# A change to a kernel

A Trainium2 kernel in raw Bass. Each change is traced through the code before it is run; then its result is given, and at the end why.

## The inputs

From the reference program:

~~~python
D_MODEL = 2048
BATCH = 1
SEQ = 256
DEPTH = 2
GRID_W = 64
CTX_LEN = 256
HD = 64
H_A = 8
D_A = H_A * HD
H_B = 12
HKV_B = 4
D_B = H_B * HD
KV_B = HKV_B * HD
H_C = 6
NOPE_C = 128
ROPE_DIM = 64
QK_C = NOPE_C + ROPE_DIM
V_C = 128
D_C = H_C * V_C
Q_LORA = 768
KV_LORA = 512
D_MIX = D_A + D_B + D_C
N_IN = 3 * D_A + D_B + 2 * KV_B + Q_LORA + KV_LORA + ROPE_DIM + D_MIX
NA_ROWS = 8
NA_COLS = 16
SW_WINDOW = 128
SW_BLOCK = 128
Q_BLOCK = 128
ROPE_BASE = 10000.0
ADA_SCALE = 0.5
EPS = 1e-6
NEG_INF = -1e30
DEPTH_2 = 1
N_META = 16
POOL_WIDTH = D_MODEL
POOL_WINDOWS = (2, 4, 8, 16)
N_POOL_GROUPS = len(POOL_WINDOWS)
POOL_GROUP = POOL_WIDTH // N_POOL_GROUPS
CONV_WIDTH = D_MODEL
CONV_K = 3
N_BRANCHES = 2
FFN_HIDDEN = ((8 * D_MODEL // 3 + 255) // 256) * 256
IN_PROJ_WIDTH = POOL_WIDTH + 3 * CONV_WIDTH + N_BRANCHES * D_MODEL
_drawn_inputs = setup_inputs
def setup_inputs(seed=0):
    out = dict(first_inputs(seed))
    for name, value in second_inputs(seed + 1).items():
        if name != "x":
            out[name + "_2"] = value
    return out
def setup_inputs(seed=0):
    import zlib
    import numpy as np
    out = dict(_drawn_inputs(seed))
    spreads = {}
    factors = {'norm_w': 8.0,
     'b_ada': 8.0,
     'qn_a': 8.0,
     'kn_a': 8.0,
     'rpb_a': 8.0,
     'qn_b': 8.0,
     'kn_b': 8.0,
     'sink_b': 8.0,
     'qa_norm': 8.0,
     'kva_norm': 8.0,
     'w_qb': 3.327,
     'qn_c': 8.0,
     'kn_c': 8.0,
     'norm_mix_g_2': 2.993,
     'b_gate_2': 8.0,
     'pool_scale_2': 47.021,
     'norm_ffn_g_2': 20.173,
     'norm_final_g_2': 7.772}
    for name, (base, spread) in spreads.items():
        noise = np.random.default_rng([zlib.crc32(name.encode()), seed]).standard_normal(out[name].shape)
        drawn = base * np.exp(spread * noise) if base else spread * noise
        out[name] = __import__('jax').numpy.asarray(drawn.astype(out[name].dtype))
    for name, factor in factors.items():
        out[name] = (out[name] * factor).astype(out[name].dtype)
    return out
~~~

## The kernel

This version passes the check below. Parts that the changes do not touch are left out, as marked.

~~~python
import concourse.bass as bass
import numpy as np
from concourse import mybir
F32 = mybir.dt.float32
F32R = mybir.dt.float32r
ALU = mybir.AluOpType
ACT = mybir.ActivationFunctionType
AXX = mybir.AxisListType.X
P = 128
D = 2048
DT = D // P
L = 256
DEPTH = 2
# ... lines 14 to 28 left out
CH = 1024
RAW = 4
RING = 3
LEAD = 2
# ... lines 33 to 35 left out
T_QN, T_KN, T_VC, T_QR, T_KVHI = 0, 6, 12, 18, 22
T_KR = (21, 26, 27)
T_AROW_C = 22
def table(fields):
    at, out = 0, {}
# ... lines 41 to 44 left out
CONST, NCONST = table([
    ("ident", P), ("band", 5 * P), ("cols", GRID_W), ("cos", 2 * HD), ("sin", 2 * HD), ("mean", 1), ("sum4", 2),
# ... lines 47 to 56 left out
    def up(self, *keys):
        self.n += self.step
        for k in keys:
            self.table[k if isinstance(k, tuple) else (k,)] = self.n
        return self.sem, self.step
    def at(self, *key):
        return self.sem, self.table[key] if Sig.known else 0
# ... lines 64 to 66 left out
    def then_inc(self, sem, step):
        return self
    def wait_ge(self, sem, n):
        return self
    def emit(self, *args, **kwargs):
        return self
    matmul = transpose = activation = tensor_tensor = tensor_scalar = scalar_tensor_tensor = emit
    tensor_copy = tensor_reduce = tensor_tensor_reduce = reciprocal = memset = dma_start = emit
class Group:
    def __init__(self, kind, layer, index, kt, width, cols, n, x, pieces, source, ready=None):
        self.kind, self.layer, self.index, self.kt, self.width, self.cols = kind, layer, index, kt, width, cols
# ... lines 78 to 84 stand in the diff
def layer_groups(l):
    qa, ka, va = 0, 512, 1024
    qb, kb, vb = 1536, 2304, 2560
    cq, ckv, kpe, z = 2816, 3584, 4096, 4160
    nq = L if l else 2 * L
# ... lines 90 to 96 left out
    for kind, cols, tt in (("ckv", cols_of(ckv, 512), tk), ("cq0", cols_of(cq, 512), tq),
                           ("cq1", cols_of(cq + 512, 256) + hb[8:], tq),
                           ("kvb", cols_of(kb, 256) + cols_of(vb, 256), tk), ("qb", hb[:8], tq),
                           ("ka", cols_of(ka, 512), tk), ("qa", cols_of(qa, 512), tq),
                           ("va", cols_of(va, 512), tk)):
        first.append(Group(kind, l, 0, DT, 512, cols, P * tt, "h", tt + 2, "w_in"))
    for i in range(3):
        c = [(h * QK_C + a, h * QK_C + a + HD) for h in (2 * i, 2 * i + 1) for a in range(0, QK_C, HD)]
        second.append(Group("wqb", l, i, 6, 384, c, nq, "cq", tq + 2, "w_qb", "cq" if i == 0 else None))
# ... lines 106 to 108 left out
    for i in range(4):
        third.append(Group("wout", l, i, DT, 512, [(512 * i, 512 * i + 512)], nq, "y", 4, "w_out",
# ... lines 111 to 138 left out
class Slot:
    def __init__(self, kind, layer, s, tile, stream, qt, streams):
        self.kind, self.layer, self.s, self.tile, self.stream, self.qt = kind, layer, s, tile, stream, qt
        self.nk = 256 if stream else 512
# ... lines 143 to 146 left out
def slots_of(kind, l):
    streams = 1 if l else 2
    out = []
    for t in range({"B": 6, "A": 4, "C": 3}[kind]):
# ... lines 151 to 154 left out
class Plan:
    def __init__(self):
        self.steps, self.splits, self.groups, self.loads = [], [], [], []
        self.pending, self.turn, self.owner = [], 0, {0: None, 4: None}
        self.queue, self.at = [], 0
# ... lines 160 to 169 left out
    def enqueue(self, groups):
        for g in groups:
            g.id, g.m0 = len(self.groups), len(self.queue)
            self.groups.append(g)
            self.queue += [(g, c) for c in range(g.nch)]
    def gemm(self, groups):
        for g in groups:
# ... lines 177 to 182 stand in the diff
            for c in range(g.nch):
                if g.ready in ("h", "hn_mix", "hn_ffn", "cq"):
                    upto = min(g.kt, 2 * c + 4)
                    for k in range(made, upto):
                        self.add("make", g, k)
                    made = upto
                if g.kind == "wqb" and (g.index == 1 or g.index == 2 and c == 0):
# ... lines 190 to 201 stand in the diff
        self.pending = []
    def ada(self, g, c):
        self.add("ada", g, c, len(self.loads))
        self.loads.append(("ada", g, c))
def make_plan():
    pl = Plan()
    every = []
    layers = [layer_groups(l) for l in range(DEPTH)]
# ... lines 210 to 224 left out
    for _ in range(LEAD):
# ... lines 226 to 230 left out
    def ada_some(n, upto):
        ada_turn()
        for _ in range(n):
            if nada[0] < upto * 8 and not full:
# ... lines 235 to 239 left out
    for l, (first, second, third) in enumerate(layers):
        upto = 20 if l == 0 else 24
        pl.add("layer", l)
# ... lines 243 to 245 left out
        pl.turn, pl.owner = 0, {0: None, 4: None}
        per = 2 if l == 0 else 1
        for kind in "BA":
            slots = slots_of(kind, l)
            for s in range(len(slots) + 4):
                pl.add("att", kind, l, slots, s)
                ada_some(per, upto)
        ada_some(-nada[0] % 8, upto)
# ... lines 254 to 259 left out
        pl.turn, pl.owner = 0, {0: None, 4: None}
        slots = slots_of("C", l)
        left = upto * 8 - nada[0]
        per = -(-left // len(slots)) + 1
        for s in range(len(slots) + 4):
            pl.add("att", "C", l, slots, s)
            ada_some(per, upto)
        while nada[0] < upto * 8:
            ada_some(8, upto)
# ... lines 269 to 283 left out
def build(nc, d):
    pl = make_plan()
# ... lines 286 to 291 left out
    a_ev, v_ev, p_ev, e_ev = sig("a_ev"), sig("v_ev"), sig("p_ev"), sig("e_ev")
    scored, turned, valued = sig("scored"), sig("turned"), sig("valued")
    maxed, normed, v_copied, a_copied, exped = (sig(n) for n in ("maxed", "normed", "v_copied", "a_copied", "exped"))
# ... lines 295 to 301 left out
    by_engine = {"PE": (used, ada_used, e_ev, scored, turned, valued), "AC": (hi, a_ev, a_copied, exped, y_hi),
                 "VE": (lo, v_ev, maxed, normed, v_copied, y_made, y_lo), "PO": (p_ev,)}
    place = [(nc.sbuf_base + 63) // 64 * 64]
    def region(nbytes):
        at = place[0]
        place[0] += (nbytes + 31) // 32 * 32
        assert place[0] <= nc.sbuf_usable_end, (place[0], nc.sbuf_usable_end)
        return at
    def sb(name, shape, dt, at):
        return nc.alloc_sbuf_tensor_at("sb_" + name, list(shape), dt, offset=at)
    def own(name, shape, dt=F32):
        return sb(name, shape, dt, region(4 * int(np.prod(shape[1:]))))
# ... lines 314 to 319 left out
    nsink = own("nsink", [P, 2 * H_B])
    stat = own("stat", [P, 4, 2, 4])
    ssq = own("ssq", [P, 8, 8])
    rq = own("rq", [P, 4, 4])
    sk = own("sk", [P, 4])
# ... lines 325 to 330 stand in the diff
    HB = 16 * TB
    HH = sb("hi", [P, DT, 512], F32R, block)
    HL = sb("lo", [P, DT, 512], F32R, block + HB)
    HF = sb("hi_f", [P, DT, 512], F32, block)
    LF = sb("lo_f", [P, DT, 512], F32, block + HB)
    bias = [sb(f"bias{t}", [P, 9, 256], F32, block + t * HB + 10 * TB) for t in range(2)]
    t_at = block + 2 * HB
    T = sb("T", [P, 32, 512], F32, t_at)
    TR = sb("T_r", [P, 32, 512], F32R, t_at)
    VB = sb("vb", [P, 4, 256], F32, t_at + T_VB * TB)
    VA = sb("va", [P, 4, 512], F32, t_at + T_VA * TB)
    VC = sb("vc", [P, 4, 768], F32, t_at + T_VC * TB)
    KP = sb("kp", [P, 4, HD], F32, t_at + 32 * TB)
    s_at = t_at + 32 * TB + 1024
    SC = sb("scr", [P, 12, 512], F32, s_at)
    PB = sb("p", [P, 2, 2, 512], F32, s_at)
    PT0 = sb("pt", [P, 2, 4, 256], F32, s_at + 4 * TB)
    PTC = sb("ptc", [P, 2, 2, 256], F32, s_at + 8 * TB)
    ZB = sb("zb", [P, 2, 512], F32, s_at + 10 * TB)
    NB = DT * N2 * 4
    PH = sb("pooled_hi", [P, DT, N2], F32R, block)
    PL = sb("pooled_lo", [P, DT, N2], F32R, block + NB)
    CHI = sb("conv_hi", [P, DT, N2], F32R, block + 2 * NB)
    CLO = sb("conv_lo", [P, DT, N2], F32R, block + 3 * NB)
    YA = sb("ya", [P, DT, N2], F32, block + 4 * NB)
    G4 = sb("g4", [P, 4, N2], F32, block + 5 * NB)
    FH = sb("ffn_hi", [P, FT, N2], F32R, block)
    FL = sb("ffn_lo", [P, FT, N2], F32R, block + FT * N2 * 4)
    hn_at = block + 2 * FT * N2 * 4
    NH = sb("hn_hi", [P, DT, N2], F32R, hn_at)
    NL = sb("hn_lo", [P, DT, N2], F32R, hn_at + NB)
# ... lines 362 to 364 left out
    RES = sb("res", [P, DT, N2], F32, res_at)
    T2 = sb("tmp2", [P, 8, N2 + 16], F32, block + 3 * NB)
    T3 = sb("tmp3", [P, 4, N2], F32, t3_at)
    T4 = sb("tmp4", [P, 4, N2], F32, hn_at)
    CV = sb("cv", [P, 4, N2 + 2], F32, block + 5 * NB)
    PS = nc.alloc_psum_tensor("ps", [P, 8, 512], F32)
    def C(name, rows=P):
# ... lines 372 to 376 left out
    ident = C("ident")
# ... lines 378 to 381 left out
    def mask_of(t, h):
        if t.stream:
            return zero256
        if t.kind == "A":
            return two(bias[t.qt][:, 2 * t.tile + h, :], (8 - 2 * t.tile - h) * 256)
        if t.kind == "B":
            return two(const[:, band0:band0 + 256], 384) if t.qt else const[:, band0 + 128:band0 + 640]
        return two(zero256, 0)
    x_of = {"h": (HH, HL, 0), "y": (HH, HL, 0), "cq": (HH[:, 10:16, :], HL[:, 10:16, :], 0),
# ... lines 391 to 396 stand in the diff
        if t.layer and t.tile % 2:
            return (LF if h else HF)[:, 0:4, 256:512]
        return PT0[:, h, :, :]
    def arow_of(g):
        if g < ADA_FIRST:
            return SC[:, 11, :]
        return T[:, T_AROW_C, :] if adaphase[g] == "C" else HF[:, 15, :]
# ... lines 404 to 411 left out
    drains = {"z": "a", "kpe": "a", "ckv": "av", "cq0": "av", "cq1": "av", "kvb": "av", "qb": "av", "ka": "av",
              "qa": "av", "va": "av", "wqb": "av", "wkvb": "av", "wout": "v", "u": "a", "gc": "a", "ya": "v", "v": "v",
# ... lines 414 to 436 left out
    def sync_engine(SP):
        SP.dma_start(param[:, :], d["param"]).then_inc(*param_in.up("in"))
        for n, what in enumerate(pl.loads):
            s = n % RAW
            if n >= RAW:
# ... lines 442 to 444 left out
                else:
                    SP.wait_ge(*lo.at(was[0].id, was[1]))
            width = CH
            if what[0] != "ada":
                g, c = what
                width = min(g.kpc, g.kt - c * g.kpc) * g.width
# ... lines 451 to 454 left out
    def tensor_engine(PE):
        def ada_chunk(g, c, n):
# ... lines 457 to 461 left out
            for j in range(2):
                k = 2 * c + j
                t = 32 * (k % 4)
                mm = PE.matmul(PS[t:t + 32, ada_bank(g), :], cond[:, k, :], raw[:, n % RAW, 512 * j:512 * j + 512],
                               start=k < 4, stop=k >= 12, tile_position=(0, t))
            mm.then_inc(*ada_used.up((g, c)))
        def ada_turn(g):
            PE.wait_ge(*a_ev.at("arow", g))
            for m in range(4):
                mm = PE.matmul(PS[:, ada_bank(g), 2 * m:2 * m + 2], arow_of(g)[:, m * P:(m + 1) * P], C("sum4"),
                               start=True, stop=True)
            mm.then_inc(*e_ev.up(("ada", g)))
        def mean(tag, buf, first, last, *keys):
            n, bank = squares_of(tag)[2:4]
            for t, a, w in token_tiles(n):
                mm = PE.matmul(PS[0:w, bank, t:t + 1], buf[:, a:a + w], C("mean"), start=first and t == 0, stop=last,
                               skip_group_check=True)
            mm.then_inc(*e_ev.up(*keys))
        def rstd_rows(tag):
            n, bank = squares_of(tag)[2:4]
            PE.wait_ge(*v_ev.at("recip", tag))
            for t, a, w in token_tiles(n):
                mm = PE.matmul(PS[:, bank, a:a + w], ssq[0:w, 0, t:t + 1].to_broadcast([w, P]), ident[0:w, 0:w],
                               start=True, stop=True)
            mm.then_inc(*e_ev.up(("rows", tag)))
        def ready(g, k):
            if g.ready == "h":
                PE.wait_ge(*v_ev.at("h", g.layer, k))
            elif g.ready == "cq":
                PE.wait_ge(*v_ev.at("cq_lo", g.layer, k))
            elif g.ready == "ckv":
                PE.wait_ge(*v_ev.at("ckv_lo", g.layer, k))
            elif g.ready == "y" and k == 0:
                PE.wait_ge(*y_lo.at("C", g.layer, 2, 0 if g.layer else 1, 1))
            elif g.ready in ("hn_mix", "hn_ffn"):
                PE.wait_ge(*v_ev.at(g.ready, k))
            elif g.ready == "pooled":
                PE.wait_ge(*v_ev.at("pooled", 4 * g.index + k))
            elif g.ready in ("conv", "mixed"):
# ... lines 501 to 513 stand in the diff
                xh, xl, off = x_of[g.x]
# ... lines 515 to 520 stand in the diff
                    for t in range(g.n // P):
                        o = PS[:, g.base + t, 0:g.width]
                        xt = slice(P * t, P * t + P)
                        PE.matmul(o, xh[:, k, xt], wh, start=k == 0, stop=False)
                        PE.matmul(o, xh[:, k, xt], wl, start=False, stop=False)
                        mm = PE.matmul(o, xl[:, k, xt], wh, start=False, stop=k == g.kt - 1)
                else:
                    for t in range(g.width // P):
                        o = PS[:, g.base + t, 0:g.n]
# ... lines 530 to 533 left out
                        mm = PE.matmul(o, wlo[:, s, w], xh[:, k, cols], start=False, stop=k == g.kt - 1)
            mm.then_inc(*used.up((g.id, c), *([("done", g.id)] if c == g.nch - 1 else [])))
        def evac(g, p):
            l = g.layer
            if g.kind == "kpe":
                if p == 0:
                    PE.wait_ge(*a_ev.at("kpt", l))
                    for t in range(4):
                        mm = PE.transpose(PS[:, g.base, t * P:(t + 1) * P], SC[:, 7, t * P:(t + 1) * P], ident)
                    mm.then_inc(*e_ev.up(("kpt", l)))
            elif g.kind in X_KINDS and g.kind != "va":
# ... lines 545 to 549 left out
                key = (g.id, t)
                PE.wait_ge(*a_ev.at("read", *key))
                PE.wait_ge(*v_ev.at("made", *key))
                if g.kind == "wkvb":
                    PE.wait_ge(*p_ev.at("roped", *key))
                b = g.base + t
                if g.kind in ("wqb", "wkvb"):
                    step = QK_C if g.kind == "wqb" else P
                    for h in range(2):
                        PE.transpose(PS[:, b, h * P:h * P + P], q[:, step * h:step * h + P], ident)
                    mm = PE.transpose(PS[:, b, 2 * P:3 * P], r[:, 0:P], ident)
                else:
                    for i in range(2 if g.kind == "kvb" else 4):
                        mm = PE.transpose(PS[:, b, i * P:i * P + P], q[:, i * P:i * P + P], ident)
                mm.then_inc(*e_ev.up(("pb", *key)))
            elif g.kind in ("wout", "wo", "down"):
                tag = {"wout": l, "wo": "wo", "down": "down"}[g.kind]
                k = 4 * g.index + p
                acc, bufs, _, bank, npool = squares_of(tag)
                if k == npool:
                    PE.wait_ge(*p_ev.at("sq", tag, npool - 1))
                    PE.wait_ge(*v_ev.at("free", before_last(g).id))
# ... lines 572 to 575 left out
        def before_last(g):
            return pl.groups[g.id - 1]
        def att(kind, l, slots, s):
            if s < len(slots):
                t = slots[s]
                if s >= 2:
                    PE.wait_ge(*maxed.at(kind, l, s - 2, 1))
                q, k = {"A": (T_QA + t.tile, T_KA + t.tile), "B": (T_QB + t.tile, T_KB + t.tile // 3),
                        "C": (None, None)}[kind]
                for h in range(2):
                    o = PS[:, 2 * (s % 2) + h, 0:t.nk]
                    half = slice(64 * h, 64 * h + 64)
                    qs, ks = slice(t.q0, t.q0 + P), slice(t.k0, t.k0 + t.nk)
                    if kind == "C":
                        head = 2 * t.tile + h
                        PE.matmul(o, T[:, T_QN + head, qs], T[:, T_KN + head, ks], start=True, stop=True,
                                  skip_group_check=True)
                        mm = PE.matmul(o, T[half, T_QR + t.tile, qs], T[half, T_KR[t.tile], ks], start=False, stop=True,
                                       tile_position=(64 * h, 0), skip_group_check=True)
                    else:
# ... lines 596 to 611 stand in the diff
                PE.wait_ge(*a_copied.at(kind, l, s - 3))
                bank = O_BANK
                if t.stream == 0 or kind == "C":
                    prior = o_prior(t)
                    if prior is not None:
                        PE.wait_ge(*y_made.at(kind, l, *prior))
                kts = (2, 3) if t.stream else (0, 1, 2, 3)
                if kind == "C":
                    for h in range(2):
                        a = P * (2 * t.tile + h)
                        for i, kt in enumerate(kts):
                            mm = PE.matmul(PS[:, bank, 256 * h:256 * h + 256], VC[:, kt, a:a + P], pt_of(t, h)[:, i, :],
                                           start=i == 0, stop=i == len(kts) - 1)
                else:
                    v, a = (VA, P * t.tile) if kind == "A" else (VB, P * (t.tile // 3))
                    for i, kt in enumerate(kts):
                        for h in range(2):
                            o = PS[64 * h:64 * h + 64, bank, 256 * t.stream:256 * t.stream + 256]
                            mm = PE.matmul(o, v[:, kt, a + 64 * h:a + 64 * h + 64], pt_of(t, h)[:, i, :], start=i == 0,
                                           stop=i == len(kts) - 1)
                mm.then_inc(*valued.up((kind, l, t.tile, t.stream)))
        for st in pl.steps:
# ... lines 634 to 643 left out
            elif st[0] == "mean":
                PE.wait_ge(*p_ev.at("sq", "x", DT - 1))
                PE.wait_ge(*const_in.at("in"))
                mean("x", squares_of("x")[0], True, True, ("msq", "x", DT - 1))
            elif st[0] == "layer":
# ... lines 649 to 663 left out
    def o_prior(t):
        if t.stream:
            return (t.tile, 0)
        return (t.tile - 1, 0 if t.layer else 1) if t.tile else None
# ... lines 668 to 679 left out
    def scalar_engine(AC):
        def split(m):
            g, c, n = pl.splits[m]
            s, r = m % RING, n % RAW
            width = min(g.kpc, g.kt - c * g.kpc) * g.width
            AC.wait_ge(*raw_in[r].at(n))
            if m >= RING:
                was = pl.splits[m - RING]
                AC.wait_ge(*used.at(was[0].id, was[1]))
            AC.activation(whi[:, s, 0:width], raw[:, r, 0:width], ACT.Copy).then_inc(*hi.up((g.id, c)))
# ... lines 690 to 694 left out
        def square(tag, k):
# ... lines 696 to 700 left out
            if k >= 3:
                if k - 2 < npool:
                    AC.wait_ge(*p_ev.at("sq", tag, k - 2))
# ... lines 704 to 715 left out
        def make_h(l, k):
# ... lines 717 to 725 left out
            if k == 0 and l:
                AC.wait_ge(*used.at("done", layer_last[l - 1].id))
# ... lines 728 to 732 left out
        def evac(g, p):
            l, gid = g.layer, g.id
            if p == 0:
                AC.wait_ge(*used.at("done", gid))
            if g.kind == "z":
# ... lines 738 to 740 left out
                AC.activation(SC[:, 8 + p, 0:g.n], PS[:, g.base + p, 0:g.n], ACT.Silu).then_inc(
# ... lines 742 to 744 left out
            elif g.kind == "va":
                if p < 4:
                    AC.activation(VA[:, p, :], PS[:, g.base + p, :], ACT.Copy).then_inc(
# ... lines 748 to 757 left out
            elif g.kind == "u":
# ... lines 759 to 763 left out
                AC.activation(T2[:, 4 * (p % 2), 16:16 + N2], PS[:, g.base + p, 0:N2], ACT.Copy).then_inc(
# ... lines 765 to 767 left out
            elif g.kind == "gc":
# ... lines 769 to 772 left out
                ins.then_inc(*a_ev.up(("gc", g.index), ("free", gid)))
# ... lines 774 to 784 left out
            elif g.kind == "gbr":
# ... lines 786 to 790 left out
                ins.then_inc(*a_ev.up(("gbr", g.index), ("free", gid)))
# ... lines 792 to 795 left out
            elif g.kind == "ffn":
# ... lines 797 to 801 left out
                AC.activation(T3[:, 2 + p, 0:L], PS[:, g.base + p, 0:L], ACT.Silu).then_inc(
# ... lines 803 to 805 left out
        def kpe(g, p):
            l = g.layer
            if p == 0:
                AC.activation(SC[:, 7, :], PS[:, g.base, :], ACT.Copy).then_inc(*a_ev.up(("kpt", l)))
                AC.wait_ge(*e_ev.at("kpt", l))
            t = p
            AC.activation(SC[:, 5, t * HD:(t + 1) * HD], PS[:, g.base, t * P:t * P + HD], ACT.Copy).then_inc(
                *a_ev.up(("kp", l, t)))
            AC.activation(SC[:, 5, 256 + t * HD:256 + (t + 1) * HD], PS[:, g.base, t * P:t * P + HD], ACT.Square,
                          accum_out=sk[:, t:t + 1]).then_inc(
                *a_ev.up(("sk", l, t), *([("free", g.id)] if t == 3 else [])))
        squared = {}
        def heads(g, p):
            l, nt = g.layer, g.n // P
            if p < nt:
                t = p
                key = (g.id, t)
                sq = SC[:, t % 2, :]
                src = PS[:, g.base + t, :]
# ... lines 825 to 837 left out
                elif g.kind == "wqb":
# ... lines 839 to 849 left out
                if g.kind not in ("ckv", "cq0"):
                    n = heads_at[g.kind][1] if g.kind in heads_at else 2
                    d_ = HD if g.kind in heads_at else QK_C
                    j = 1 + (g.id * 4 + t) % 6
                    AC.wait_ge(*v_ev.at("ss", *key))
                    AC.activation(ssq[:, j, 0:n], ssq[:, j, 0:n], ACT.Sqrt, bias=C("eps"), scale=1.0 / d_).then_inc(
                        *a_ev.up(("root", *key)))
            t = p - 2
            if t >= 0:
                key = (g.id, t)
                b = PS[:, g.base + t, :]
                tok = slice(P * t, P * t + P)
                lat = t < 2
                free = [("free", g.id)] if t == nt - 1 else []
                AC.wait_ge(*e_ev.at("pb", *key))
                def out(tile, n, src, scale):
                    o = T[:, tile:tile + n, tok]
                    i = b[:, src * P:(src + n) * P].rearrange("p (a b) -> p a b", b=P)
                    if scale is None:
# ... lines 869 to 885 left out
                elif g.kind == "wqb":
# ... lines 887 to 889 left out
                ins.then_inc(*a_ev.up(("pa", *key), *free))
        def latent_roots(l):
            AC.wait_ge(*v_ev.at("rq_sum", l))
            AC.activation(rq[:, :, 0], rq[:, :, 0], ACT.Sqrt, bias=C("eps"), scale=1.0 / Q_LORA)
            AC.activation(rq[:, :, 2], rq[:, :, 2], ACT.Sqrt, bias=C("eps"), scale=1.0 / KV_LORA).then_inc(
# ... lines 895 to 900 left out
            if k == 0:
                AC.wait_ge(*v_ev.at("cq_lo", l, 5))
            AC.activation(TR[:, T_KVHI + k, :], T[:, T_CKV + k, :], ACT.Copy,
                          scale=Pm("kva_norm", 4 * l + k)).then_inc(*a_ev.up(("ckv", l, k)))
        def att(kind, l, slots, s):
# ... lines 906 to 912 stand in the diff
                    if kind == "B":
                        i = H_B * l + 2 * t.tile + h
                        ins = AC.activation(st_[:, 3:4], Pm("sink", i), ACT.Exp, bias=st_[:, 0:1])
                    ins.then_inc(*exped.up((kind, l, s, h)))
            if s >= 2 and s - 2 < len(slots):
                t = slots[s - 2]
                AC.wait_ge(*turned.at(kind, l, s - 2, 1))
                prior = pt_prior(t)
                if prior is not None:
                    AC.wait_ge(*valued.at(kind, l, prior, t.stream))
                AC.activation(pt_of(t, 1)[:, :, P * t.qt:P * t.qt + P],
                              PS[:, 5, 0:t.nk].rearrange("p (a b) -> p a b", b=P), ACT.Copy).then_inc(
                    *a_copied.up((kind, l, s - 2)))
            for t, h in finishing(kind, slots, s):
# ... lines 927 to 929 left out
        for st in pl.steps:
            if st[0] == "start":
                AC.wait_ge(*param_in.at("in"))
                AC.wait_ge(*p_ev.at("cond0"))
# ... lines 934 to 944 left out
            elif st[0] == "layer":
# ... lines 946 to 952 left out
            elif st[0] == "make":
                g, k = st[1:]
                if g.ready == "h":
                    make_h(g.layer, k)
                elif g.ready == "cq":
                    make_cq(g.layer, k)
# ... lines 959 to 962 left out
            elif st[0] == "sqrt_table":
                AC.activation(ssq[:, 7, 0:1], C("eps"), ACT.Sqrt)
# ... lines 965 to 973 left out
    def pt_prior(t):
        back = 2 if t.layer and t.stream == 0 else 1
        return t.tile - back if t.tile >= back else None
    def finishing(kind, slots, s):
        if s >= 4 and s - 4 < len(slots):
            t = slots[s - 4]
            if kind == "C":
# ... lines 981 to 983 left out
    def y_of(t, h):
        nq = L if t.layer else 2 * L
        if t.kind == "C":
            return 10 + 2 * t.tile + h, slice(256 * t.stream, 256 * t.stream + 256), h
        return (t.tile if t.kind == "A" else 4 + t.tile), slice(0, nq), t.tile % 2
    def vector_engine(VE):
        def mine(ins, *keys):
            return ins.then_inc(*v_ev.up(*keys))
        def split(m):
            g, c, n = pl.splits[m]
            s, r = m % RING, n % RAW
            width = min(g.kpc, g.kt - c * g.kpc) * g.width
            VE.wait_ge(*hi.at(g.id, c))
            VE.tensor_tensor(wlo[:, s, 0:width], raw[:, r, 0:width], whi[:, s, 0:width].bitcast(F32),
                             ALU.subtract).then_inc(*lo.up((g.id, c)))
# ... lines 999 to 1056 left out
        def evac(g, p):
            l, gid = g.layer, g.id
            if p == 0:
                VE.wait_ge(*used.at("done", gid))
            if g.kind in X_KINDS and g.kind != "va":
                heads(g, p)
            elif g.kind == "wout":
# ... lines 1064 to 1071 left out
                ins.then_inc(*v_ev.up(("x", l, k), *([("free", gid)] if p == 3 else [])))
            elif g.kind in ("wo", "down"):
                k = 4 * g.index + p
                VE.tensor_tensor(RES[:, k, META:], RES[:, k, META:], PS[:, g.base + p, 0:L], ALU.add).then_inc(
                    *v_ev.up(("x", g.kind, k), *([("free", gid)] if p == 3 else [])))
            elif g.kind == "u":
                k, w_ = 4 * g.index + p, WINDOWS[g.index]
                base = 4 * (p % 2)
# ... lines 1080 to 1092 left out
                VE.scalar_tensor_tensor(T2[:, base + 3, 0:L], T2[:, src, 16 + META:16 + N2], 1.0 / w_,
                                        T2[:, base, 16 + META:16 + N2], ALU.mult, ALU.subtract).then_inc(
                    *v_ev.up(("pool_sum", k)))
                VE.wait_ge(*a_ev.at("pooled", k))
                VE.tensor_tensor(PL[:, k, 0:L], T2[:, base + 3, 0:L], PH[:, k, 0:L].bitcast(F32), ALU.subtract).then_inc(
                    *v_ev.up(("pooled", k)))
            elif g.kind == "ya":
# ... lines 1100 to 1102 left out
                ins.then_inc(*v_ev.up(("ya", g.index), ("free", gid)))
            elif g.kind == "v":
# ... lines 1105 to 1107 left out
                ins.then_inc(*v_ev.up(("cv", g.index), ("free", gid)))
            elif g.kind == "gb":
# ... lines 1110 to 1120 left out
                VE.tensor_tensor(Y, Y, PS[:, g.base + p, 0:L], ALU.mult).then_inc(
# ... lines 1122 to 1130 left out
            elif g.kind == "mix":
# ... lines 1132 to 1137 left out
                VE.tensor_tensor(Y, PS[:, g.base + p, 0:L], G4[:, p, 0:L], ALU.mult).then_inc(
# ... lines 1139 to 1144 left out
            elif g.kind == "ffn":
# ... lines 1146 to 1150 left out
                VE.tensor_tensor(Y, T3[:, 2 + p, 0:L], PS[:, g.base + 2 + p, 0:L], ALU.mult).then_inc(
# ... lines 1152 to 1154 left out
        def heads(g, p):
            l, nt = g.layer, g.n // P
            if p < nt:
# ... lines 1158 to 1163 left out
                if t >= 3:
                    VE.wait_ge(*e_ev.at("pb", g.id, t - 3))
                if t >= 2 and g.kind == "wqb":
                    VE.wait_ge(*e_ev.at("pb", g.id, t - 2))
# ... lines 1168 to 1170 left out
                elif g.kind in heads_at:
# ... lines 1172 to 1184 left out
                    if g.kind in rope_kind and lat:
                        VE.wait_ge(*p_ev.at("swapped", *key))
# ... lines 1187 to 1191 left out
                else:
                    VE.wait_ge(*a_ev.at("sqh", *key))
                    if g.kind == "wqb":
# ... lines 1195 to 1210 left out
                        if lat:
                            VE.tensor_tensor(q3, s3, f.to_broadcast([P, 2, QK_C]), ALU.mult).then_inc(
                                *v_ev.up(("normed", *key)))
                            VE.wait_ge(*p_ev.at("swapped", *key))
# ... lines 1215 to 1242 left out
            if t >= 0:
                key = (g.id, t)
                free = [("free", g.id)] if t == nt - 1 else []
                if g.kind in ("wqb", "wkvb"):
                    VE.wait_ge(*a_ev.at("pa", *key))
                    tile = T_QR + g.index if g.kind == "wqb" else T_KR[g.index]
                    w_ = wq[:, 4 * l + 3:4 * l + 4] if g.kind == "wqb" else Pm("kn_r", l)
                    o, i = T[:, tile, P * t:P * t + P], PS[:, g.base + t, 2 * P:3 * P]
                    ins = VE.tensor_copy(o, i) if t < 2 else VE.tensor_scalar(o, i, w_, None, ALU.mult)
                    ins.then_inc(*v_ev.up(("pv", *key), *free))
                elif free:
                    v_ev.table["free", g.id] = v_ev.n
# ... lines 1255 to 1271 left out
            VE.scalar_tensor_tensor(TR[:, T_CKV + k, :], T[:, T_CKV + k, :], Pm("kva_norm", 4 * l + k),
                                    TR[:, T_KVHI + k, :].bitcast(F32), ALU.mult, ALU.subtract).then_inc(
                *v_ev.up(("ckv_lo", l, k)))
        def att(kind, l, slots, s):
            if s < len(slots):
# ... lines 1277 to 1289 stand in the diff
                t = slots[s - 1]
                for h in range(2):
                    st_ = stat[:, (s - 1) % 4, h, :]
                    VE.wait_ge(*exped.at(kind, l, s - 1, h))
                    if kind == "B":
                        VE.tensor_tensor(st_[:, 1:2], st_[:, 1:2], st_[:, 3:4], ALU.add).then_inc(*v_ev.up())
# ... lines 1296 to 1302 stand in the diff
                VE.wait_ge(*turned.at(kind, l, s - 2, 0))
                prior = pt_prior(t)
                if prior is not None:
                    VE.wait_ge(*valued.at(kind, l, prior, t.stream))
                VE.tensor_copy(pt_of(t, 0)[:, :, P * t.qt:P * t.qt + P],
                               PS[:, 4, 0:t.nk].rearrange("p (a b) -> p a b", b=P)).then_inc(
                    *v_copied.up((kind, l, s - 2)))
            done = finishing(kind, slots, s)
            for t, h in done:
                y, n, zb = y_of(t, h)
                VE.wait_ge(*valued.at(kind, l, t.tile, t.stream))
                if t.stream == 0 or kind != "C":
                    VE.wait_ge(*z_in[zb].at(l, y))
                src = PS[:, O_BANK, 256 * h:256 * h + 256] if kind == "C" else PS[:, O_BANK, n]
                ins = VE.tensor_tensor(ZB[:, zb, n], src, ZB[:, zb, n], ALU.mult)
            if done:
                ins.then_inc(*y_made.up((kind, l, t.tile, t.stream)))
            for t, h in done:
# ... lines 1321 to 1324 left out
        for st in pl.steps:
            if st[0] == "start":
                VE.wait_ge(*param_in.at("in"))
                for l in range(DEPTH):
# ... lines 1329 to 1339 left out
            elif st[0] == "layer":
# ... lines 1341 to 1345 left out
            elif st[0] == "make":
                g, k = st[1:]
                if g.ready == "h":
                    make_h(g.layer, k)
                elif g.ready == "cq":
                    make_cq(g.layer, k)
# ... lines 1352 to 1370 left out
    layer_last = [None] * DEPTH
    for g in pl.groups:
        if g.kind == "wout" and g.index == 3:
            layer_last[g.layer] = g
    def pool_engine(PO):
        def square(tag, k):
            acc, bufs, n, _, npool = squares_of(tag)
            if 1 <= k < npool:
                PO.wait_ge(*a_ev.at("sq", tag, k))
                if k > 1:
                    PO.wait_ge(*p_ev.last())
                PO.tensor_tensor(acc[:, 0:n], acc[:, 0:n], bufs[k % 2][:, 0:n], ALU.add).then_inc(*p_ev.up(("sq", tag, k)))
        def load_rope(l):
            PO.dma_start(rope[:, :, :, :].rearrange("p a b c -> p (a b c)"), d["rope"][l]).then_inc(*rope_in.up(l))
        def make_rope(l):
            PO.wait_ge(*rope_in.at(l))
            for j, name in enumerate(("cos", "sin")):
                v = rope[:, :, j, :]
                PO.tensor_tensor(v, v, C(name).unsqueeze(1).to_broadcast([P, 4, 2 * HD]), ALU.mult).then_inc(*p_ev.up())
            PO.wait_ge(*p_ev.last())
            for kind, scale in ((0, HD ** -0.5), (2, QK_C ** -0.5)):
                v = rope[:, kind, :, :]
                PO.tensor_scalar(v, v, float(scale), None, ALU.mult).then_inc(*p_ev.up(("rope", l)))
            PO.wait_ge(*p_ev.last())
        def swap(dst, src, n, kind, t, *keys):
            w_ = rope[:, kind, 1, t * HD:(t + 1) * HD].rearrange("p (b c) -> p b c", c=32)
            PO.wait_ge(*p_ev.last())
# ... lines 1398 to 1402 left out
            ins.then_inc(*p_ev.up(*keys))
        def heads(g, p):
# ... lines 1405 to 1410 left out
            if g.kind in rope_kind and t < 2:
                a, n = heads_at[g.kind]
                PO.wait_ge(*v_ev.at("normed", *key))
                swap(r[:, 0:n * HD].rearrange("p (h c) -> p h c", c=HD),
                     q[:, a:a + n * HD].rearrange("p (h c) -> p h c", c=HD), n, rope_kind[g.kind], t, ("swapped", *key))
            elif g.kind == "wqb" and t < 2:
                PO.wait_ge(*v_ev.at("normed", *key))
                swap(r[:, 0:P].rearrange("p (h c) -> p h c", c=HD),
                     q[:, 0:384].rearrange("p (h c) -> p h c", c=QK_C)[:, :, P:QK_C], 2, 2, t, ("swapped", *key))
            elif g.kind == "wkvb":
                j = 1 + (g.id * 4 + t) % 6
                PO.wait_ge(*v_ev.at("rs", *key))
                if t >= 2:
                    PO.wait_ge(*e_ev.at("pb", g.id, t - 2))
# ... lines 1425 to 1428 left out
        def kpe(g, t):
# ... lines 1430 to 1432 left out
            if t >= 2:
                PO.tensor_copy(KP[:, t, :], src).then_inc(*p_ev.up(("kp", l, t), *([("free", g.id)] if t == 3 else [])))
# ... lines 1435 to 1437 left out
            PO.tensor_tensor(KP[:, t, :], src, rope[:, 3, 0, t * HD:(t + 1) * HD], ALU.mult).then_inc(*p_ev.up())
            PO.wait_ge(*p_ev.last())
            PO.tensor_tensor(KP[:, t, :], KP[:, t, :], r, ALU.add).then_inc(*p_ev.up(("kp", l, t)))
# ... lines 1441 to 1445 left out
        def load_bias(l, t):
            PO.dma_start(bias[t][:, 0:8, :].rearrange("p a b -> p (a b)"), d["bias"][l, t]).then_inc(*bias_in[t].up(l))
            PO.memset(bias[t][:, 8, :], 0.0).then_inc(*p_ev.up())
        def mask_bias(l, t):
            PO.wait_ge(*bias_in[t].at(l))
            v = bias[t][:, 0:8, :].rearrange("p a (b c) -> p (a b) c", c=GRID_W)
            PO.tensor_tensor(v, v, C("cols").unsqueeze(1).to_broadcast([P, 4 * H_A, GRID_W]), ALU.add).then_inc(
                *p_ev.up(("bias", l, t)))
        prior = {0: None, 1: None}
        for st in pl.steps:
            if st[0] == "start":
                PO.memset(cond[:, :, :], 0.0).then_inc(*p_ev.up(("cond0",)))
# ... lines 1458 to 1464 left out
            elif st[0] == "evac":
                g, p = st[1:]
                if g.kind == "z":
                    i = 4 * g.index + p
                    PO.wait_ge(*a_ev.at("z", g.layer, i))
                    PO.dma_start(d["z"][i][:, 0:g.n], SC[:, 8 + p, 0:g.n]).then_inc(*z_out[p].up((g.layer, g.index)))
# ... lines 1471 to 1496 left out
            elif st[0] == "att":
                kind, l, slots, s = st[1:]
# ... lines 1499 to 1501 left out
                    if kind == "C" and not t.ends_tile:
# ... lines 1503 to 1562 left out
def pack(inputs):
# ... lines 1564 to 1568 left out
    for n, what in enumerate(loads):
        if what[0] == "ada":
            g, c = what[1:]
            w = f["w_ada"][g // 12]
            k0, nk, cols, width = 2 * c, 2, [(g % 12 * 512, g % 12 * 512 + 512)], 512
        else:
# ... lines 1575 to 1580 left out
            k0, nk, cols, width = c * g.kpc, min(g.kpc, g.kt - c * g.kpc), g.cols, g.width
        blk = w[k0 * P:(k0 + nk) * P].reshape(nk, P, -1)
        dst = stream[n, :, :nk * width].reshape(P, nk, width)
        at = 0
# ... lines 1585 to 1647 left out
~~~

## The check

Each version is built for the chip and then run in the instruction-level simulator with its race detector on. The run must end, and the outputs must be finite and agree with the reference within bounds. A version can fail by a data race, a semaphore race, a deadlock, NaN or inf, wrong values, a read of memory that it has not written, or a refusal by the build. The simulator fills memory that was never written with NaN and refuses most reads of bytes that still belong to an earlier tile.

## Change 1, to the kernel above

~~~diff
--- before.py
+++ after.py
@@ -78,7 +78,7 @@
         self.n, self.x, self.pieces, self.source, self.ready = n, x, pieces, source, ready
         self.kpc = CH // width
         self.nch = -(-kt // self.kpc)
-        self.base = self.before = self.id = None
+        self.base = self.before = self.after = self.id = None
 X_KINDS = ("ckv", "cq0", "cq1", "kvb", "qb", "ka", "qa", "va", "wqb", "wkvb")
 def cols_of(a, n, step=HD):
     return [(c, c + step) for c in range(a, a + n, step)]
@@ -177,6 +177,8 @@
             g.base = 4 * self.turn
             self.turn ^= 1
             g.before, self.owner[g.base] = self.owner[g.base], g
+        for g, after in zip(groups, groups[1:] + [None]):
+            g.after, g.starts = None, True
             done = 0
             waiting, self.pending = self.pending, []
             made = 0
@@ -190,12 +192,17 @@
                     self.add("make_kv", g.layer, 3 * (g.index - 1) + c)
                 while len(self.splits) < g.m0 + c + 1 + LEAD and self.at < len(self.queue):
                     self.split()
+                if c == g.nch - 1 and after is not None and done == len(waiting):
+                    g.after = after
                 self.add("chunk", g, c)
-                upto = len(waiting) if c == g.nch - 1 else (c + 1) * len(waiting) // g.nch
+                upto = -(-(c + 1) * len(waiting) // g.nch)
                 for p in waiting[done:upto]:
                     self.add("evac", *p)
                 done = upto
             self.pending = [(g, p) for p in range(g.pieces)]
+        for g in groups:
+            if g.after is not None:
+                g.after.starts = False
     def flush(self):
         for p in self.pending:
             self.add("evac", *p)
@@ -325,6 +332,7 @@
     rope = own("rope", [P, 4, 2, 2 * HD])
     raw = own("raw", [P, RAW, CH])
     whi = own("whi", [P, RING, CH], F32R)
+    whi_f = sb("whi_f", [P, RING, CH], F32, place[0] - 4 * RING * CH)
     wlo = own("wlo", [P, RING, CH], F32R)
     TB = 2048
     block = region(16 * TB * 2 + 32 * TB + 1024 + 12 * TB)
@@ -391,6 +399,15 @@
             "ckv": (TR[:, T_KVHI:T_KVHI + 4, :], TR[:, T_CKV:T_CKV + 4, :], 0),
             "hn": (NH, NL, 0), "latent": (NH, NL, META), "conv": (CHI, CLO, 0),
             "mixed": (PH, PL, 0), "ffn": (FH, FL, 0)}
+    def p_of(t, h):
+        if t.s % 3 < 2:
+            return PB[:, t.s % 3, h, 0:t.nk]
+        return whi_f[:, idle_slot[t.kind, t.layer], 512 * h:512 * h + t.nk]
+    idle_slot = {}
+    for l in range(DEPTH):
+        for kinds, first_kind in (("BA", "wqb"), ("C", "wout")):
+            for kind in kinds:
+                idle_slot[kind, l] = next((g.m0 + LEAD) % RING for g in pl.groups if g.kind == first_kind and g.layer == l)
     def pt_of(t, h):
         if t.stream:
             return PTC[:, h, :, :]
@@ -501,13 +518,16 @@
                 PE.wait_ge(*v_ev.at(g.ready, k))
             elif g.ready == "ffn":
                 PE.wait_ge(*v_ev.at("ffn", k))
+        def banks_free(g):
+            if g.before is not None:
+                for e in drains[g.before.kind]:
+                    PE.wait_ge(*{"a": a_ev, "v": v_ev, "p": p_ev}[e].at("free", g.before.id))
         def chunk(g, c):
             m = g.m0 + c
             s = m % RING
             PE.wait_ge(*lo.at(g.id, c))
-            if c == 0 and g.before is not None:
-                for e in drains[g.before.kind]:
-                    PE.wait_ge(*{"a": a_ev, "v": v_ev, "p": p_ev}[e].at("free", g.before.id))
+            if c == 0 and g.starts:
+                banks_free(g)
             if g.x == "pooled":
                 xh, xl, off = PH[:, 4 * g.index:4 * g.index + 4, :], PL[:, 4 * g.index:4 * g.index + 4, :], 0
             else:
@@ -515,6 +535,8 @@
             ks = range(c * g.kpc, min(g.kt, (c + 1) * g.kpc))
             for j, k in enumerate(ks):
                 ready(g, k)
+                if k == g.kt - 1 and g.after is not None:
+                    banks_free(g.after)
                 w0 = j * g.width
                 if g.kind in X_KINDS:
                     wh, wl = whi[:, s, w0:w0 + g.width], wlo[:, s, w0:w0 + g.width]
@@ -596,16 +618,15 @@
                         mm = PE.matmul(o, T[half, q, qs], T[half, k, ks], start=True, stop=True,
                                        tile_position=(64 * h, 0))
                     mm.then_inc(*scored.up((kind, l, s, h)))
-            if 1 <= s <= len(slots):
-                t = slots[s - 1]
+            if 2 <= s < len(slots) + 2:
+                t = slots[s - 2]
                 for h in range(2):
-                    PE.wait_ge(*normed.at(kind, l, s - 1, h))
-                    if s >= 2:
-                        PE.wait_ge(*(a_copied if h else v_copied).at(kind, l, s - 2))
+                    PE.wait_ge(*normed.at(kind, l, s - 2, h))
+                    if s >= 3:
+                        PE.wait_ge(*(a_copied if h else v_copied).at(kind, l, s - 3))
                     for kt in range(t.nk // P):
-                        mm = PE.transpose(PS[:, 4 + h, kt * P:kt * P + P], PB[:, (s - 1) % 2, h, kt * P:kt * P + P],
-                                          ident)
-                    mm.then_inc(*turned.up((kind, l, s - 1, h)))
+                        mm = PE.transpose(PS[:, 4 + h, kt * P:kt * P + P], p_of(t, h)[:, kt * P:kt * P + P], ident)
+                    mm.then_inc(*turned.up((kind, l, s - 2, h)))
             if s >= 3 and s - 3 < len(slots) and slots[s - 3].ends_stream:
                 t = slots[s - 3]
                 PE.wait_ge(*v_copied.at(kind, l, s - 3))
@@ -906,7 +927,7 @@
             if s < len(slots):
                 t = slots[s]
                 for h in range(2):
-                    p_ = PB[:, s % 2, h, 0:t.nk]
+                    p_ = p_of(t, h)
                     st_ = stat[:, s % 4, h, :]
                     AC.wait_ge(*maxed.at(kind, l, s, h))
                     ins = AC.activation(p_, p_, ACT.Exp, bias=st_[:, 0:1], scale=-1.0, accum_out=st_[:, 1:2])
@@ -1277,13 +1298,13 @@
                 t = slots[s]
                 for h in range(2):
                     VE.wait_ge(*scored.at(kind, l, s, h))
-                    if s >= 2:
-                        VE.wait_ge(*turned.at(kind, l, s - 2, h))
+                    if s >= 3:
+                        VE.wait_ge(*turned.at(kind, l, s - 3, h))
                     if kind == "A" and s < 2 and h == 0:
                         VE.wait_ge(*p_ev.at("bias", l, s))
                     i = H_B * l + 2 * t.tile + h
                     first = nsink[:, i:i + 1] if kind == "B" else BIG
-                    VE.tensor_tensor_reduce(PB[:, s % 2, h, 0:t.nk], PS[:, 2 * (s % 2) + h, 0:t.nk], mask_of(t, h), -1.0,
+                    VE.tensor_tensor_reduce(p_of(t, h), PS[:, 2 * (s % 2) + h, 0:t.nk], mask_of(t, h), -1.0,
                                             first, ALU.add, ALU.min, stat[:, s % 4, h, 0:1]).then_inc(
                         *maxed.up((kind, l, s, h)))
             if 1 <= s <= len(slots):
@@ -1296,7 +1317,7 @@
                         VE.wait_ge(*v_ev.last())
                     VE.reciprocal(st_[:, 2:3], st_[:, 1:2]).then_inc(*v_ev.up())
                     VE.wait_ge(*v_ev.last())
-                    p_ = PB[:, (s - 1) % 2, h, 0:t.nk]
+                    p_ = p_of(t, h)
                     VE.tensor_scalar(p_, p_, st_[:, 2:3], None, ALU.mult).then_inc(*normed.up((kind, l, s - 1, h)))
             if s >= 2 and s - 2 < len(slots):
                 t = slots[s - 2]
~~~

### Trace

1. The hunks in order.
- H1: `Group` gains `after`.
- H2: `gemm` is split in two loops; `g.after`, `g.starts` are set; `upto` rounds up; `starts = False` for every group that is some `g.after`.
- H3: `whi_f`, an F32 alias of `whi`, shape [P, 3, 1024].
- H4: `p_of` gives PB for `t.s % 3 < 2`, else `whi_f[:, idle_slot]`; `idle_slot = (g.m0 + LEAD) % RING`.
- H5: `banks_free`; the "free" waits move to the last k of the previous group.
- H6: PE transposes slot s-2 (was s-1), banks 4 and 5; `normed`, `turned`, `a_copied`, `v_copied`.
- H7: ACT Exp on `p_of`.
- H8, H9: VE writes and scales `p_of`; the `turned` wait goes to s-3.

2. H3 placement. `own` reserves 4·3·1024 = 12288 bytes, a multiple of 32, so `place[0] - 4 * RING * CH` is the start of `whi`. No space is added. The slice `512*h : 512*h + nk` ends at 1024 at most, inside one ring slot. The alias is F32 in SBUF, a legal operand for ACT, VE and the transpose; `HF` aliases `HH` in the same manner.

3. H2, evac pacing. With 6 waiting pieces and nch = 8 (kt 16, kpc 2), `upto` runs 1, 2, 3, 3, 4, 5, 6, 6; the old run was 0, 1, 2, 3, 3, 4, 5, 6. At c = 7, `done` = 6 and `after` is set. For wqb: kpc = 1024//384 = 2, nch = 3, 6 waiting: 2, 4, 6; at c = 2 `done` = 4, so `after` stays None and the next group keeps `starts` True. The final `upto` always equals `len(waiting)`; every piece is issued.

4. H5, can the early wait deadlock? `g.after.before` owns the other base: bases alternate 0, 4, so it is the group before g, whose pieces are `waiting`. The first loop has assigned all `before` already. With `done == len(waiting)` all its evac steps, including the one carrying "free", precede the last chunk of g in plan order on every engine. PE's own evac work for that group is earlier in PE's stream. For the first group of a `gemm` call, `waiting` may be empty and `after.before` is None or a flushed group. No cycle is found. The wait still stands before the first matmul of `g.after` in PE's stream, so the banks stay guarded.

5. H2, does earlier evac break a `make`? Piece 0 is now issued after chunk 0. `make` for "cq" stands before chunk c with `upto = min(kt, 2c+4)`, unchanged. ACT's `AC.wait_ge(*used.at("done", gid))` names the previous group, already issued. In "wout", `PE.wait_ge(*v_ev.at("free", before_last(g).id))` names a still older group. Moving evacs earlier keeps their relative order; scratch sharing with `make_h` lies in lines left out.

6. H4, which slot is idle? Before chunk c the plan holds splits up to `g.m0 + c + 1 + LEAD`. For the last chunk of the phase, m = m0' - 1 with m0' the next group's start: `len(splits)` = m0' + 2, so splits m0' and m0'+1 are done ahead. They occupy slots m0' % 3 and (m0'+1) % 3. Slot (m0'+2) % 3 = (m0'-1) % 3 held the last chunk, which is dead once PE read it. The index picks dead bytes, provided wqb 0 follows B/A and wout 0 follows C; `next(...)` takes index 0 first in `pl.groups`.

7. First write into `whi_f`, kind B slot 2: VE's `tensor_tensor_reduce` after `scored.at(kind, l, 2, h)`. The last reader is the PE chunk m0'-1, earlier on PE than the score matmul. The Trainium skill, "TensorE: Matmul & The Clock Gate", states that matmuls start and end in program order, so `scored` covers it. VE's own split read of that slot raised `lo`, which PE waited on. The write is ordered.

8. Rotation of three buffers. Slot s uses buffer s % 3; VE waits `turned(s-3, h)`, raised by PE at step s-1. For s = 3: PB[0], last read by the transpose of slot 0 at step 2. For s = 5: `whi_f`, transposed for slot 2 at step 4. PE at step s waits `normed(s-2)`, raised in VE step s-1, which needs only `scored(s-1)`, `turned(s-4)`, `exped`. Banks 4/5: PE at step s waits `copied(s-3)`, raised at step s-1 by ACT and VE; copies of s-2 at step s wait `turned(s-2)` from PE step s. The value matmul for s-3 at step s has its copies from step s-1. All waits point backward or to PE's same step; the last slot n-1 is transposed at step n+1 < n+4. `stat` index s % 4 is untouched.

9. Across kinds B to A. A slot 0 writes PB after `scored(A,0)`, later on PE than every B transpose. A's first transpose (s = 2) overwrites banks 4/5 with no `copied` wait, as s ≥ 3 is false. The last B value matmul waited `v_copied` and `a_copied` for the last slot, under `ends_stream`, earlier on PE; the definition of `ends_stream` is left out. With a last slot ending its stream this closes.

10. Return of the slot to the splits. Split m = m0'+2 is added just before chunk 0 of wqb 0. ACT runs `AC.activation(whi[:, s, 0:width], raw...)` after `raw_in` and `used.at(was)` for m0'-1; that `used` was raised before attention and says nothing of the transposes. Does another line order it? ACT's last attention copy waits `turned.at(kind, l, n-1, 1)`, the final transpose; by PE completion order all reads of `whi_f` by PE are done before it. VE's scale write raised `normed`, and ACT's Exp raised `exped`, which VE waited on; PE waited on `normed` before `turned`. The chain exped, normed, turned reaches ACT before the split. Which slot last used `whi_f` does not matter, since all precede the last transpose. The overwrite is ordered.

11. Reads under each name. `whi_f` bytes [512h, 512h+nk) are written by VE before Exp and transpose read them. `whi` slot bytes are rewritten by ACT over `0:width` before VE and PE read `0:width`. Ada chunks during attention read `raw`, not `whi`; `ada_some` adds no split in the printed lines. `t.s` is stored by `Slot`; that it equals the list position is set in lines left out, and `maxed` keys use the position.

12. Verdict. No deadlock, unordered access or wrong slot follows from the printed lines. The riskiest new access is ACT's split into the borrowed `whi` slot, closed by `AC.wait_ge(*turned.at(kind, l, s - 2, 1))` on the last slot; next is VE's first write, closed by `scored`. Residual risk is a race from earlier evacs in omitted scratch use. The forecast is a pass.

Verdict before the run: it passes the check (chance of passing: 72 in 100).

### Result

The version passed the check. It also gave the right result on a Trainium2 chip.

## Why change 1 passed

A near version deadlocked:

~~~text
DeadlockException: Deadlock detected!
simulate(): machine quiescent with 12 timeline(s) still parked — deadlock:
  Core 0: ACT waits for PE, PE waits for ACT.
  Core 0: ACT is stuck at I-26392 (Activation, kernel.py:886): e_ev (Sem111) is 53 and must be >= 54. PE I-6246 (Matmult, kernel.py:577) would add 1, but comes 16 instructions after I-6229, where PE is stuck; 88 more instructions would add to it.
  Core 0: PE is stuck at I-6229 (EventSemaphore, just before kernel.py:541): a_ev (Sem108) is 199 and must be >= 201. ACT I-26392 (Activation, kernel.py:886) would add 1, but ACT is stuck at it; 550 more instructions would add to it.
[cut]
~~~

From that version to this one:

~~~diff
--- before.py
+++ after.py
@@ -179,5 +179,5 @@
             g.before, self.owner[g.base] = self.owner[g.base], g
         for g, after in zip(groups, groups[1:] + [None]):
-            g.after, g.starts = after, g is groups[0]
+            g.after, g.starts = None, True
             done = 0
             waiting, self.pending = self.pending, []
@@ -193,4 +193,6 @@
                 while len(self.splits) < g.m0 + c + 1 + LEAD and self.at < len(self.queue):
                     self.split()
+                if c == g.nch - 1 and after is not None and done == len(waiting):
+                    g.after = after
                 self.add("chunk", g, c)
                 upto = -(-(c + 1) * len(waiting) // g.nch)
@@ -199,4 +201,7 @@
                 done = upto
             self.pending = [(g, p) for p in range(g.pieces)]
+        for g in groups:
+            if g.after is not None:
+                g.after.starts = False
     def flush(self):
         for p in self.pending:
~~~

The weakest place is the early `banks_free(g.after)` before the last k of group g. It waits for "free" of `g.after.before`, the group whose pieces are `waiting`. For a group drained by `heads`, ACT raises that key with its last "pa" piece, after `AC.wait_ge(*e_ev.at("pb", *key))`, and PE raises "pb" in its own `evac` transposes.

The rule comes from the code: PE may wait for "free" only once all its evac steps for that group stand earlier in its stream. The guard `done == len(waiting)` enforces it. Otherwise `g.after` stays None, the next group keeps `starts` True, and the wait stays at that group's first chunk.

The near version set `g.after` unconditionally. With nch = 3 and 6 waiting pieces, `upto` runs 2, 4, 6, so pieces 4 and 5 follow the last chunk. The message fits. PE is stuck at I-6229 with a_ev at 199, needing 201, likely those two "pa" increments. ACT I-26392 needs e_ev at 54 from I-6246, 16 instructions behind PE's wait. The message names no group; a three-chunk one such as "wqb" is likely.

The borrowed `whi` slot is ordered by `scored` before VE's first write and by ACT's last `turned` wait before the next split. For both, PE's order rests on the Trainium skill, "TensorE: Matmul & The Clock Gate": matmuls start and end in program order.

The trace in hindsight. Steps 3 and 4 decided it: `done` = 4 of 6 for "wqb", and the guard. Step 12 ranked the borrowed slot riskiest and omitted this guard, which the near version's deadlock shows to be necessary.

Step 8 is false in "needs only `scored(s-1)`, `turned(s-4)`, `exped`": for kind A slots 0 and 1, VE also waits `p_ev.at("bias", l, s)`. It is also false in "All waits point backward or to PE's same step": ACT's `AC.wait_ge(*maxed.at(kind, l, s, h))` points to VE's same step. No cycle followed.

Steps 5 (scratch sharing), 6 (group order), 9 (`ends_stream`) and 11 (`t.s`) rested on left-out lines. The pass with the race detector on settles them for the simulator, and the chip run gave the right result.

To carry over. When a buffer-free wait is moved earlier in an engine's stream, check that every step of that same engine on which the awaited signal depends still comes before the wait. Run the pacing formula for the group with the fewest chunks.
